# SBUF pool tags declared early in setup, with the weight tiles' allocation moved into a helper

A Trainium2 kernel in Tile, reviewed for correctness before it was run.

## The reference

~~~python
import jax, jax.numpy as jnp
from jax import lax
import numpy as np
D_MODEL = 1024
BATCH = 1
SEQ = 512
DEPTH = 2
DEC_BATCH = 1
DEC_SEQ = 512
PAST_LEN = 128
PLE_DIM = 256
GRID_W = 64
N_BRANCH = 4
BRANCH_W = D_MODEL // 2
RET_HEADS = 4
RET_QK = BRANCH_W // (2 * RET_HEADS)
RET_V = BRANCH_W // RET_HEADS
RET_CHUNK = 128
ROPE_BASE = 10000.0
NAT_HEADS = 8
NAT_HD = BRANCH_W // NAT_HEADS
NAT_WIN_ROWS = 8
NAT_WIN_COLS = 16
LRU_BLOCKS = 8
LRU_BW = BRANCH_W // LRU_BLOCKS
LRU_CONV = 4
LRU_C = 8.0
HGRN_HEADS = 4
HGRN_DK = BRANCH_W // HGRN_HEADS
HGRN_DV = BRANCH_W // HGRN_HEADS
HGRN_CHUNK = 32
EPS = 1e-6
IN_SPLIT_SIZES = (
    RET_HEADS * RET_QK, RET_HEADS * RET_QK, RET_HEADS * RET_V, BRANCH_W,
    BRANCH_W, BRANCH_W, BRANCH_W, BRANCH_W,
    BRANCH_W, BRANCH_W,
    HGRN_HEADS * HGRN_DK, HGRN_HEADS * HGRN_DK, HGRN_HEADS * HGRN_DK,
    HGRN_HEADS * HGRN_DV, BRANCH_W,
)
W_IN = sum(IN_SPLIT_SIZES)
IN_SPLIT_POINTS = tuple(int(c) for c in np.cumsum(IN_SPLIT_SIZES)[:-1])
kernel_name = 'hybrid_bidir_gated_encoder'
F32 = jnp.float32
def rms_norm(x, g):
    xf = x.astype(F32)
    y = xf * lax.rsqrt(jnp.mean(xf * xf, axis=-1, keepdims=True) + EPS)
    return (y * g.astype(F32)).astype(x.dtype)
def head_rms(o):
    return o * lax.rsqrt(jnp.mean(o * o, axis=-1, keepdims=True) + EPS)
def rev_t(a):
    return jnp.flip(a, axis=1)
def rotary(x, pos):
    half = x.shape[-1] // 2
    inv = ROPE_BASE ** (-jnp.arange(half, dtype=F32) / half)
    ang = pos[:, None] * inv[None, :]
    cos = jnp.cos(ang)[:, None, :]
    sin = jnp.sin(ang)[:, None, :]
    x1, x2 = x[..., :half], x[..., half:]
    return jnp.concatenate([x1 * cos - x2 * sin, x1 * sin + x2 * cos], axis=-1)
def retention_scan(q, k, v, log_gamma):
    B, T, H, dk = q.shape
    dv = v.shape[-1]
    C = RET_CHUNK
    N = T // C
    qc = q.reshape(B, N, C, H, dk)
    kc = k.reshape(B, N, C, H, dk)
    vc = v.reshape(B, N, C, H, dv)
    tt = jnp.arange(C, dtype=F32)
    diff = tt[:, None] - tt[None, :]
    intra = jnp.where(diff >= 0, jnp.exp(jnp.maximum(diff, 0.0)[None] * log_gamma[:, None, None]), 0.0)
    scores = jnp.einsum('bnthd,bnshd->bnhts', qc, kc) * intra
    o = jnp.einsum('bnhts,bnshv->bnthv', scores, vc)
    k_tail = jnp.exp((C - 1 - tt)[:, None] * log_gamma[None, :])
    local = jnp.einsum('bnshd,sh,bnshv->bnhdv', kc, k_tail, vc)
    chunk_decay = jnp.exp(C * log_gamma)[:, None, None]
    def step(state, loc):
        return chunk_decay * state + loc, state
    _, prev = lax.scan(step, jnp.zeros((B, H, dk, dv), F32), jnp.moveaxis(local, 1, 0))
    prev = jnp.moveaxis(prev, 0, 1)
    q_head = jnp.exp((tt + 1.0)[:, None] * log_gamma[None, :])
    o = o + jnp.einsum('bnthd,th,bnhdv->bnthv', qc, q_head, prev)
    return o.reshape(B, T, H, dv)
def retention_branch(q, k, v, decay_logit):
    B, T, _ = q.shape
    pos = jnp.arange(T, dtype=F32)
    qh = rotary(q.astype(F32).reshape(B, T, RET_HEADS, RET_QK), pos)
    kh = rotary(k.astype(F32).reshape(B, T, RET_HEADS, RET_QK), pos) * (RET_QK ** -0.5)
    vh = v.astype(F32).reshape(B, T, RET_HEADS, RET_V)
    log_gamma = jax.nn.log_sigmoid(decay_logit.astype(F32))
    o = retention_scan(qh, kh, vh, log_gamma[0]) + rev_t(
        retention_scan(rev_t(qh), rev_t(kh), rev_t(vh), log_gamma[1]))
    return head_rms(o).reshape(B, T, BRANCH_W).astype(q.dtype)
def neighbourhood_attention_branch(q, k, v, rpb):
    B, T, _ = q.shape
    rows = T // GRID_W
    wr = min(NAT_WIN_ROWS, rows)
    n_cb = GRID_W // NAT_WIN_COLS
    kw = 2 * NAT_WIN_COLS
    grid = (B, rows, GRID_W, NAT_HEADS, NAT_HD)
    qg = (q * (NAT_HD ** -0.5)).reshape(B, rows, n_cb, NAT_WIN_COLS, NAT_HEADS, NAT_HD)
    kg = k.reshape(grid)
    vg = v.reshape(grid)
    qcols = jnp.arange(GRID_W).reshape(n_cb, NAT_WIN_COLS)
    kstart = jnp.clip(jnp.arange(n_cb) * NAT_WIN_COLS - NAT_WIN_COLS // 2, 0, GRID_W - kw)
    kcols = kstart[:, None] + jnp.arange(kw)
    wstart = jnp.clip(qcols - NAT_WIN_COLS // 2, 0, GRID_W - NAT_WIN_COLS)
    col_ok = (kcols[:, None, :] >= wstart[..., None]) & (kcols[:, None, :] < wstart[..., None] + NAT_WIN_COLS)
    dc_idx = jnp.clip(kcols[:, None, :] - qcols[..., None] + NAT_WIN_COLS - 1, 0, 2 * NAT_WIN_COLS - 2)
    rpb = rpb.astype(F32)
    def row_block(r):
        rs = jnp.clip(r - wr // 2, 0, rows - wr)
        kb = lax.dynamic_slice_in_dim(kg, rs, wr, axis=1)[:, :, kcols]
        vb = lax.dynamic_slice_in_dim(vg, rs, wr, axis=1)[:, :, kcols]
        qr = qg[:, r]
        s = jnp.einsum('bjqhd,bwjkhd->bhjqwk', qr, kb).astype(F32)
        dr_idx = rs + jnp.arange(wr) - r + NAT_WIN_ROWS - 1
        bias = rpb[:, dr_idx[:, None, None, None], dc_idx[None]]
        bias = bias.transpose(0, 2, 3, 1, 4)
        s = jnp.where(col_ok[:, :, None, :], s + bias, -jnp.inf)
        p = jax.nn.softmax(s, axis=(-2, -1)).astype(vb.dtype)
        return jnp.einsum('bhjqwk,bwjkhd->bjqhd', p, vb)
    o = lax.map(row_block, jnp.arange(rows))
    return jnp.moveaxis(o, 0, 1).reshape(B, T, BRANCH_W).astype(q.dtype)
def rg_lru(xc, wa, ba, wx, bx, lam, reverse):
    B, T, W = xc.shape
    xb = xc.reshape(B, T, LRU_BLOCKS, LRU_BW)
    r = jax.nn.sigmoid(jnp.einsum('btnj,njk->btnk', xb, wa.astype(F32)).reshape(B, T, W) + ba.astype(F32))
    i = jax.nn.sigmoid(jnp.einsum('btnj,njk->btnk', xb, wx.astype(F32)).reshape(B, T, W) + bx.astype(F32))
    log_a = -LRU_C * r * jax.nn.softplus(-lam.astype(F32))
    a = jnp.exp(log_a)
    b = jnp.sqrt(-jnp.expm1(2.0 * log_a)) * (i * xc)
    def combine(e1, e2):
        a1, b1 = e1
        a2, b2 = e2
        return a1 * a2, a2 * b1 + b2
    _, h = lax.associative_scan(combine, (a, b), axis=1, reverse=reverse)
    return h
def rglru_branch(xin, conv_w, conv_b, wa, ba, wx, bx, lam):
    C = xin.shape[-1]
    xc = lax.conv_general_dilated(
        xin.astype(F32), conv_w.astype(F32)[:, None, :], window_strides=(1,),
        padding=[(LRU_CONV // 2, LRU_CONV - 1 - LRU_CONV // 2)],
        dimension_numbers=('NWC', 'WIO', 'NWC'), feature_group_count=C) + conv_b.astype(F32)
    h = rg_lru(xc, wa[0], ba[0], wx[0], bx[0], lam[0], False) + rg_lru(xc, wa[1], ba[1], wx[1], bx[1], lam[1], True)
    return h.astype(xin.dtype)
def gla_chunk(q, k, v, log_f):
    B, T, H, dk = q.shape
    dv = v.shape[-1]
    C = HGRN_CHUNK
    N = T // C
    def chunks(a):
        return jnp.moveaxis(a.reshape(B, N, C, H, a.shape[-1]), 1, 0)
    causal = jnp.tril(jnp.ones((C, C), bool))[None, :, :, None, None]
    def step(S, inp):
        qn, kn, vn, gn = inp
        b = jnp.cumsum(gn, axis=1)
        o_inter = jnp.einsum('bthk,bhkv->bthv', qn * jnp.exp(b), S)
        diff = b[:, :, None] - b[:, None, :]
        dec = jnp.exp(jnp.where(causal, diff, -jnp.inf))
        att = jnp.einsum('btshk,bshk->bhts', qn[:, :, None] * dec, kn)
        o_intra = jnp.einsum('bhts,bshv->bthv', att, vn)
        b_last = b[:, -1]
        S = jnp.exp(b_last)[..., None] * S + jnp.einsum('bshk,bshv->bhkv', kn * jnp.exp(b_last[:, None] - b), vn)
        return S, o_inter + o_intra
    _, o = lax.scan(step, jnp.zeros((B, H, dk, dv), F32), (chunks(q), chunks(k), chunks(v), chunks(log_f)))
    return jnp.moveaxis(o, 0, 1).reshape(B, T, H, dv)
def hgrn2_branch(q, f_fwd, f_bwd, i, lb, gain):
    B, T, _ = q.shape
    kshape = (B, T, HGRN_HEADS, HGRN_DK)
    qh = jax.nn.silu(q.astype(F32)).reshape(kshape)
    vh = i.astype(F32).reshape(B, T, HGRN_HEADS, HGRN_DV)
    def gates(zf, lb_d):
        f = lb_d + (1.0 - lb_d) * jax.nn.sigmoid(zf.astype(F32))
        return (1.0 - f).reshape(kshape), jnp.log(f).reshape(kshape)
    k_f, g_f = gates(f_fwd, lb[0])
    k_b, g_b = gates(f_bwd, lb[1])
    o = gla_chunk(qh, k_f, vh, g_f) + rev_t(gla_chunk(rev_t(qh), rev_t(k_b), rev_t(vh), rev_t(g_b)))
    o = head_rms(o) * gain.astype(F32).reshape(HGRN_HEADS, HGRN_DV)
    return o.reshape(B, T, BRANCH_W).astype(q.dtype)
def hgrn_lower_bounds(logits):
    sm = jax.nn.softmax(logits.astype(F32), axis=0)
    return jnp.cumsum(sm, axis=0) - sm[0:1]
def mixer_layer(x, p_l, g_mix, w_in_l, ret_logit, rpb, conv_w, conv_b, wa, ba, wx, bx, lam, lb, hgrn_gain,
                w_br, w_mg, w_o, g_ple, w_pg, w_pp):
    h = rms_norm(x, g_mix)
    z = h @ w_in_l
    (rq, rk, rv, rg, nq, nk, nv, ng, lx, lg, hq, hff, hfb, hi, hg) = jnp.split(z, IN_SPLIT_POINTS, axis=-1)
    branches = (
        retention_branch(rq, rk, rv, ret_logit) * jax.nn.silu(rg),
        neighbourhood_attention_branch(nq, nk, nv, rpb) * jax.nn.silu(ng),
        rglru_branch(lx, conv_w, conv_b, wa, ba, wx, bx, lam) * jax.nn.silu(lg),
        hgrn2_branch(hq, hff, hfb, hi, lb, hgrn_gain) * jax.nn.silu(hg),
    )
    merged = jax.nn.sigmoid(h @ w_mg[0]) * (branches[0] @ w_br[0])
    for j in range(1, N_BRANCH):
        merged = merged + jax.nn.sigmoid(h @ w_mg[j]) * (branches[j] @ w_br[j])
    x = x + merged @ w_o
    gate = jax.nn.sigmoid(rms_norm(x, g_ple) @ w_pg)
    return x + gate * (p_l.astype(x.dtype) @ w_pp)
def encoder(x, p, lb_all, weights):
    (norm_mix, w_in, ret_decay_logit, nat_rpb, lru_conv_w, lru_conv_b, lru_wa, lru_ba, lru_wx, lru_bx,
     lru_lambda, hgrn_norm, w_branch, w_merge, w_out, ple_norm, w_ple_gate, w_ple_proj, final_norm) = weights
    for l in range(DEPTH):
        x = mixer_layer(x, p[l], norm_mix[l], w_in[l], ret_decay_logit[l], nat_rpb[l], lru_conv_w[l], lru_conv_b[l],
                        lru_wa[l], lru_ba[l], lru_wx[l], lru_bx[l], lru_lambda[l], lb_all[l], hgrn_norm[l],
                        w_branch[l], w_merge[l], w_out[l], ple_norm[l], w_ple_gate[l], w_ple_proj[l])
    return rms_norm(x, final_norm)
def setup_inputs(seed: int = 0) -> dict:
    key = jax.random.key(seed)
    ks = jax.random.split(key, 24)
    def nrm(k, shape, scale):
        return jax.random.normal(k, shape, F32) * scale
    ret_base = jnp.asarray(np.log(2.0 ** (5.0 + np.arange(RET_HEADS)) - 1.0), F32)
    a_c = jax.random.uniform(ks[14], (DEPTH, 2, BRANCH_W), F32, 0.9, 0.999)
    a = a_c ** (1.0 / LRU_C)
    return {
        'x_prompt': nrm(ks[0], (BATCH, SEQ, D_MODEL), 1.0),
        'x_sample': nrm(ks[1], (DEC_BATCH, DEC_SEQ, D_MODEL), 1.0),
        'p_prompt': nrm(ks[2], (DEPTH, BATCH, SEQ, PLE_DIM), 1.0),
        'p_sample': nrm(ks[3], (DEPTH, DEC_BATCH, DEC_SEQ, PLE_DIM), 1.0),
        'norm_mix': 1.0 + nrm(ks[4], (DEPTH, D_MODEL), 0.05),
        'w_in': nrm(ks[5], (DEPTH, D_MODEL, W_IN), D_MODEL ** -0.5),
        'ret_decay_logit': ret_base + nrm(ks[6], (DEPTH, 2, RET_HEADS), 0.05),
        'nat_rpb': nrm(ks[7], (DEPTH, NAT_HEADS, 2 * NAT_WIN_ROWS - 1, 2 * NAT_WIN_COLS - 1), 0.02),
        'lru_conv_w': nrm(ks[8], (DEPTH, LRU_CONV, BRANCH_W), LRU_CONV ** -0.5),
        'lru_conv_b': nrm(ks[9], (DEPTH, BRANCH_W), 0.02),
        'lru_wa': nrm(ks[10], (DEPTH, 2, LRU_BLOCKS, LRU_BW, LRU_BW), LRU_BW ** -0.5),
        'lru_ba': nrm(ks[11], (DEPTH, 2, BRANCH_W), 0.02),
        'lru_wx': nrm(ks[12], (DEPTH, 2, LRU_BLOCKS, LRU_BW, LRU_BW), LRU_BW ** -0.5),
        'lru_bx': nrm(ks[13], (DEPTH, 2, BRANCH_W), 0.02),
        'lru_lambda': jnp.log(a) - jnp.log1p(-a),
        'hgrn_lb_logits': nrm(ks[15], (DEPTH, 2, HGRN_HEADS * HGRN_DK), 0.5),
        'hgrn_norm': 1.0 + nrm(ks[16], (DEPTH, HGRN_HEADS * HGRN_DV), 0.05),
        'w_branch': nrm(ks[17], (DEPTH, N_BRANCH, BRANCH_W, D_MODEL), BRANCH_W ** -0.5),
        'w_merge': nrm(ks[18], (DEPTH, N_BRANCH, D_MODEL, D_MODEL), D_MODEL ** -0.5),
        'w_out': nrm(ks[19], (DEPTH, D_MODEL, D_MODEL), D_MODEL ** -0.5),
        'ple_norm': 1.0 + nrm(ks[20], (DEPTH, D_MODEL), 0.05),
        'w_ple_gate': nrm(ks[21], (DEPTH, D_MODEL, D_MODEL), D_MODEL ** -0.5),
        'w_ple_proj': nrm(ks[22], (DEPTH, PLE_DIM, D_MODEL), PLE_DIM ** -0.5),
        'final_norm': 1.0 + nrm(ks[23], (D_MODEL,), 0.05),
    }
def reference(x_prompt, x_sample, p_prompt, p_sample, norm_mix, w_in, ret_decay_logit, nat_rpb, lru_conv_w,
              lru_conv_b, lru_wa, lru_ba, lru_wx, lru_bx, lru_lambda, hgrn_lb_logits, hgrn_norm, w_branch,
              w_merge, w_out, ple_norm, w_ple_gate, w_ple_proj, final_norm):
    lb_all = hgrn_lower_bounds(hgrn_lb_logits)
    weights = (norm_mix, w_in, ret_decay_logit, nat_rpb, lru_conv_w, lru_conv_b, lru_wa, lru_ba, lru_wx, lru_bx,
               lru_lambda, hgrn_norm, w_branch, w_merge, w_out, ple_norm, w_ple_gate, w_ple_proj, final_norm)
    y_prompt = encoder(x_prompt, p_prompt, lb_all, weights)
    y_sample = encoder(x_sample, p_sample, lb_all, weights)
    return (y_prompt, y_sample)
_drawn_inputs = setup_inputs
def setup_inputs(seed=0):
    import zlib
    import numpy as np
    out = dict(_drawn_inputs(seed))
    spreads = {}
    factors = {'nat_rpb': 64.0,
     'lru_ba': 40.745,
     'lru_bx': 28.798,
     'hgrn_lb_logits': 5.213,
     'hgrn_norm': 3.181,
     'ple_norm': 4.987}
    for name, (base, spread) in spreads.items():
        noise = np.random.default_rng([zlib.crc32(name.encode()), seed]).standard_normal(out[name].shape)
        drawn = base * np.exp(spread * noise) if base else spread * noise
        out[name] = __import__('jax').numpy.asarray(drawn.astype(out[name].dtype))
    for name, factor in factors.items():
        out[name] = (out[name] * factor).astype(out[name].dtype)
    return out
~~~

## The kernel before

This version passed the check below.

Parts that the change does not touch are left out, as marked.

~~~python
import itertools
from contextlib import ExitStack
import numpy as np
import concourse.bass as bass
import concourse.tile as tile
from concourse import bacc, mybir
from concourse.bass_utils import run_bass_kernel_spmd
F32 = mybir.dt.float32
F32R = mybir.dt.float32r
U8 = mybir.dt.uint8
AF = mybir.ActivationFunctionType
ALU = mybir.AluOpType
AX = mybir.AxisListType
PSUM = bass.MemoryType.PSUM
DRAM = bass.MemoryType.DRAM
P = 128
T = 512
DM = 1024
KD = 8
DEPTH = 2
EPS = 1e-6
END = object()
SPLIT = np.cumsum([0, 256, 256, 512, 512, 512, 512, 512, 512, 512, 512, 512, 512, 512, 512, 512])
(C_RQ, C_RK, C_RV, C_RG, C_NQ, C_NK, C_NV, C_NG, C_LX, C_LG, C_HQ, C_HFF, C_HFB, C_HI, C_HG) = [
    int(c) for c in SPLIT[:-1]]
def unit_list():
    u = []
    for q in range(4):
        u.append(("v", C_HI, q))
    for n in range(4):
        for base in (C_HQ, C_HFF, C_HFB, C_HG):
            u.append(("z", base + 128 * n))
    for q in range(4):
        u.append(("v", C_RV, q))
    for base, n in ((C_RQ, 2), (C_RK, 2), (C_RG, 4)):
        for i in range(n):
            u.append(("z", base + 128 * i))
    for j in (3, 0, 1, 2):
        if j == 0:
            for q in range(4):
                u.append(("v", C_NV, q))
            for base in (C_NQ, C_NK, C_NG):
                for i in range(4):
                    u.append(("z", base + 128 * i))
        if j == 1:
            for base in (C_LX, C_LG):
                for i in range(4):
                    u.append(("z", base + 128 * i))
        for mp in range(4):
            u.append(("br", j, mp))
            u.append(("mg", j, 2 * mp))
            u.append(("mg", j, 2 * mp + 1))
    for m in range(8):
        u.append(("wo", m))
    for i in range(2):
        u.append(("pp", i))
    for m in range(8):
        u.append(("pg", m))
    return u
UNITS = unit_list()
UIDX = {u: i for i, u in enumerate(UNITS)}
NU = len(UNITS)
VOFF = {}
_n = 0
for _l in range(DEPTH):
    for _name, _w in (("mix", 8), ("ple", 8), ("gain", 4), ("cw", 16), ("cb", 4), ("ba", 8), ("bx", 8)):
        VOFF[(_name, _l)] = _n
        _n += _w
VOFF["fin"] = _n
_n += 8
VOFF["sp"] = _n
_n += 40
VOFF["lb"] = _n
_n += 16
NVEC = _n
class Trunk:
    def __init__(self, ctx, tc, io, order, dbg=None):
        self.tc = tc
        self.nc = tc.nc
        self.io = io
        self.order = order
        self.dbg = dbg or {}
        self.sb = ctx.enter_context(tc.tile_pool(name="sb", bufs=1))
        self.ps = ctx.enter_context(tc.tile_pool(name="ps", bufs=1, space=PSUM))
        self.dr = ctx.enter_context(tc.tile_pool(name="dr", bufs=1, space=DRAM))
    def s2(self, name, dt=F32):
        return self.sb.tile([P, T], dt, tag="s2", name=name, bufs=13)
    def k4(self, name, dt=F32):
        return self.sb.tile([P, 2, T], dt, tag="k4", name=name, bufs=14)
    def flat(self, name, w):
        return self.k4(name)[:].rearrange("p a t -> p (a t)")[:, 0:w]
    def b8(self, name, dt=F32):
        return self.sb.tile([P, 4, T], dt, tag="b8", name=name, bufs=5)
    def m2(self, name):
        return self.sb.tile([P, T], F32, tag="m2", name=name, bufs=8)
    def tiny(self, name, w=4):
        return self.sb.tile([P, w], F32, tag=f"tiny{w}", name=name, bufs=4)
    def mm(self, name):
        return self.ps.tile([P, T], F32, tag="mm", name=name, bufs=4)
    def co(self, name):
        return self.ps.tile([P, T], F32, tag="co", name=name, bufs=4)
    @staticmethod
    def view(t, off, dims):
        ap = t[:] if not isinstance(t, bass.AP) else t
        return bass.AP(ap.tensor, ap.offset + off, [list(ap.ap[0])] + [list(d) for d in dims])
    def const(self, name, shape, src):
        t = self.sb.tile(shape, F32, tag=name, name=name)
        self.nc.sync.dma_start(out=t, in_=src)
        return t
    def setup(self):
        nc, sb, io = self.nc, self.sb, self.io
        self.vec = self.const("vec", [P, NVEC], io["vec"])
        self.hh = sb.tile([P, KD, T], F32R, tag="hh", name="hh")
        self.hl = sb.tile([P, KD, T], F32R, tag="hl", name="hl")
        self.R = [sb.tile([P, 16], F32, tag=f"R{g}", name=f"R{g}") for g in range(2)]
        self.ones = sb.tile([P, 1], F32, tag="ones", name="ones")
        nc.vector.memset(self.ones, 1.0)
        self.onesr = sb.tile([P, P], F32R, tag="onesr", name="onesr")
        nc.scalar.activation(self.onesr, self.ones[:].to_broadcast([P, P]), AF.Copy)
        self.mhalf = sb.tile([P, 16], F32, tag="mhalf", name="mhalf")
        nc.vector.memset(self.mhalf, -0.5)
    def levels(self):
        lv = self.flat("lvf", 5 * P).rearrange("p (a t) -> p a t", t=P)
        self.nc.sync.dma_start(out=lv, in_=self.io["lvl"])
        self.lvl = self.sb.tile([P, 5, P], U8, tag="lvl", name="lvl")
        self.nc.gpsimd.tensor_copy(self.lvl, lv)
        yield
    def parameters(self):
        nc, sb, io = self.nc, self.sb, self.io
        V = nc.vector
        vec = self.vec
        def keep(name, w):
            return sb.tile([P, w], F32, tag=name, name=name)
        scratch = self.s2("scr")
        used = iter(range(0, T, 40))
        def temp():
            return scratch[:, (o := next(used)):o + 40]
        x = vec[:, VOFF["sp"]:VOFF["sp"] + 40]
        sp = self.sp = keep("spv", 40)
        ax, u, s, q = [temp() for _ in range(4)]
        V.tensor_scalar(out=ax, in0=x, scalar1=-1.0, scalar2=None, op0=ALU.mult)
        V.tensor_tensor(out=ax, in0=ax, in1=x, op=ALU.max)
        nc.scalar.activation(u, ax, AF.Exp, scale=-1.0)
        V.tensor_scalar_add(s, u, 2.0)
        V.reciprocal(s, s)
        V.tensor_mul(s, s, u)
        V.tensor_mul(u, s, s)
        V.tensor_scalar(out=q, in0=u, scalar1=2.0 / 17.0, scalar2=None, op0=ALU.mult)
        for n in range(7, 0, -1):
            V.scalar_tensor_tensor(out=q, in0=q, scalar=2.0 / (2 * n + 1), in1=u, op0=ALU.add, op1=ALU.mult)
        V.scalar_tensor_tensor(out=q, in0=q, scalar=2.0, in1=s, op0=ALU.add, op1=ALU.mult)
        V.tensor_scalar(out=sp, in0=x, scalar1=-1.0, scalar2=0.0, op0=ALU.mult, op1=ALU.max)
        V.tensor_add(sp, sp, q)
        self.cA = keep("cA", 16)
        V.tensor_scalar(out=self.cA, in0=sp[:, 0:16], scalar1=-4.0, scalar2=None, op0=ALU.mult)
        self.lgam = keep("lgam", 24)
        V.tensor_scalar(out=self.lgam, in0=sp[:, 16:40], scalar1=-1.0, scalar2=None, op0=ALU.mult)
        self.kdec = keep("kdec", 16)
        ktab = temp()[:, 0:16]
        nc.sync.dma_start(out=ktab, in_=io["ktab"])
        V.tensor_mul(self.kdec, self.lgam[:, 0:16], ktab)
        nc.scalar.activation(self.kdec, self.kdec, AF.Exp)
        self.gdec = keep("gdec", 8)
        nc.scalar.activation(self.gdec, self.lgam[:, 16:24], AF.Exp, scale=128.0)
        lo = VOFF["lb"]
        a0, a1 = vec[:, lo:lo + 8], vec[:, lo + 8:lo + 16]
        mx, e0, e1, rs = [temp()[:, 0:8] for _ in range(4)]
        lb = temp()
        V.tensor_tensor(out=mx, in0=a0, in1=a1, op=ALU.max)
        V.tensor_sub(e0, a0, mx)
        V.tensor_sub(e1, a1, mx)
        nc.scalar.activation(e0, e0, AF.Exp)
        nc.scalar.activation(e1, e1, AF.Exp)
        V.tensor_add(rs, e0, e1)
        V.reciprocal(rs, rs)
        V.tensor_mul(e0, e0, rs)
        V.tensor_mul(e1, e1, rs)
        V.tensor_sub(lb[:, 0:8], e0, e0)
        V.tensor_add(mx, e0, e1)
        V.tensor_sub(lb[:, 8:16], mx, e0)
        self.fa, self.fb, self.ka, self.nka = keep("fa", 16), keep("fb", 16), keep("ka", 16), keep("nka", 16)
        V.tensor_scalar(out=self.fa, in0=lb[:, 0:16], scalar1=-0.5, scalar2=0.5, op0=ALU.mult, op1=ALU.add)
        V.tensor_scalar(out=self.fb, in0=lb[:, 0:16], scalar1=0.5, scalar2=0.5, op0=ALU.mult, op1=ALU.add)
        V.tensor_scalar(out=self.ka, in0=self.fa, scalar1=0.5, scalar2=None, op0=ALU.mult)
        V.tensor_scalar(out=self.nka, in0=self.fa, scalar1=-0.5, scalar2=None, op0=ALU.mult)
        self.hb = keep("hbias", 32)
        for l in range(DEPTH):
            o = VOFF[("ba", l)]
            V.tensor_scalar(out=self.hb[:, 16 * l:16 * l + 16], in0=vec[:, o:o + 16], scalar1=0.5, scalar2=None,
                            op0=ALU.mult)
        yield
    def vcol(self, name, l, i):
        o = (VOFF[name] if l is None else VOFF[(name, l)]) + i
        return self.vec[:, o:o + 1]
    def split(self, src, hi, lo, scale=1.0, eng=None):
        nc = self.nc
        nc.scalar.activation(hi, src, AF.Copy, scale=scale)
        if scale == 1.0:
            (eng or nc.vector).tensor_sub(lo, src, hi.bitcast(F32))
        else:
            nc.vector.scalar_tensor_tensor(out=lo, in0=src, scalar=scale, in1=hi.bitcast(F32), op0=ALU.mult,
                                           op1=ALU.subtract)
    def weights(self, l, unit, eng=None):
        if (l, unit) in self.ahead:
            return self.ahead.pop((l, unit))
        nc, sb = self.nc, self.sb
        i = UIDX[unit]
        raw = sb.tile([P, DM], F32, tag="wr", name=f"wr{i}", bufs=2)
        nc.sync.dma_start(out=raw, in_=self.io["wu"][l, i])
        hi = sb.tile([P, DM], F32R, tag="wh", name=f"wh{i}", bufs=3)
        lo = sb.tile([P, DM], F32R, tag="wl", name=f"wl{i}", bufs=3)
        self.split(raw, hi[:], lo[:], eng=eng)
        return hi, lo
    def mm3(self, out, wh, wl, xh, xl, start, stop):
        t = self.nc.tensor
        t.matmul(out, lhsT=wh, rhs=xh, start=start, stop=False)
        t.matmul(out, lhsT=wh, rhs=xl, start=False, stop=False)
        t.matmul(out, lhsT=wl, rhs=xh, start=False, stop=stop)
    def ztile(self, l, unit, xh=None, xl=None, bank=None):
        wh, wl = self.weights(l, unit)
        ps = (bank or self.mm)("z")
        for k in range(KD):
            h, lo = (self.hh[:, k], self.hl[:, k]) if xh is None else (xh[k], xl[k])
            c = slice(128 * k, 128 * k + 128)
            self.mm3(ps, wh[:, c], wl[:, c], h, lo, k == 0, k == KD - 1)
            if k == KD // 2 - 1:
                yield
        return ps
    def vproj(self, l, base, out, scaled=False):
        ps = [self.mm(f"v{c}") for c in range(4)]
        for q in range(4):
            wh, wl = self.weights(l, ("v", base, q))
            for kk in range(2):
                k = 2 * q + kk
                w = slice(512 * kk, 512 * kk + 512)
                for c in range(4):
                    t = slice(128 * c, 128 * c + 128)
                    self.mm3(ps[c], self.hh[:, k, t], self.hl[:, k, t], wh[:, w], wl[:, w], k == 0, k == KD - 1)
                if k < KD - 1:
                    yield
        V = self.b8("V")
        for c in range(4):
            self.nc.scalar.activation(V[:, c], ps[c], AF.Copy, scale=self.col[:, c:c + 1] if scaled else 1.0)
        out["V"] = V
        yield
    def halves(self, t):
        hi, lo = self.s2("sh", F32R), self.s2("sl", F32R)
        self.split(t[:], hi[:], lo[:])
        return hi, lo
    def rtok(self, sq, n, r):
        nc = self.nc
        c = self.co("ss")
        for i, x in enumerate(sq):
            nc.tensor.matmul(c, lhsT=self.onesr, rhs=x, start=i == 0, stop=i == 1)
        s = self.s2("st")
        nc.vector.transpose(s, c)
        ms = self.tiny("ms", 16)
        nc.vector.tensor_scalar(out=ms, in0=s[:].rearrange("p (b t) -> p b t", t=32)[:, :, 0], scalar1=1.0 / n,
                                scalar2=EPS, op0=ALU.mult, op1=ALU.add)
        nc.gpsimd.tensor_tensor(out=r, in0=ms, in1=self.mhalf, op=ALU.pow)
    def rfull(self, r):
        t = self.s2("rf")
        self.nc.vector.transpose(t[:].rearrange("p (b t) -> p b t", t=32), r[:].unsqueeze(2).to_broadcast([P, 16, 32]))
        return t
    def sumsq(self, acc, x, first, eng=None):
        nc = self.nc
        if first:
            nc.scalar.activation(acc, x, AF.Square)
        else:
            s = self.s2("sq")
            nc.scalar.activation(s, x, AF.Square)
            (eng or nc.gpsimd).tensor_tensor(out=acc, in0=acc, in1=s, op=ALU.add)
    def whole(self, gen):
        try:
            while True:
                next(gen)
        except StopIteration as e:
            return e.value
    def silu2(self, l, unit, name):
        nc = self.nc
        ps = self.whole(self.ztile(l, unit, bank=self.co))
        th = self.s2("th")
        nc.scalar.activation(th, ps, AF.Tanh, scale=0.5)
        g = self.s2(name)
        nc.vector.scalar_tensor_tensor(out=g, in0=th, scalar=1.0, in1=ps, op0=ALU.add, op1=ALU.mult)
        return g
    def finish_head(self, o, gate, gain, name, out):
        nc = self.nc
        sq = self.s2("osq")
        nc.scalar.activation(sq, o, AF.Square)
        sq = self.halves(sq)
        t = self.s2("ot")
        if gain is None:
            nc.vector.tensor_mul(t, o, gate)
        else:
            nc.vector.scalar_tensor_tensor(out=t, in0=o, scalar=gain, in1=gate, op0=ALU.mult, op1=ALU.mult)
        yield
        yield
        r = self.tiny("rt", 16)
        self.rtok(sq, P, r)
        nc.vector.tensor_mul(t, t, self.rfull(r))
        out.append(self.out_pair(t, name))
        yield
    def out_pair(self, t, name):
        b = self.k4("bo" + name, F32R)
        self.split(t, b[:, 0], b[:, 1], 0.5)
        return b
    def x_src(self, g, l, m):
        return self.io["xT"][g, m] if l == 0 else self.x1[g][m]
    def norm_input(self, g):
        acc = self.s2("acc")
        for m in range(8):
            x = self.s2("xin")
            self.nc.sync.dma_start(out=x, in_=self.io["xT"][g, m])
            self.sumsq(acc, x, m == 0)
            yield
        yield
        acc = self.halves(acc)
        for _ in range(3):
            yield
        self.rtok(acc, DM, self.R[g])
        yield
    def start(self, g, l):
        nc = self.nc
        x = []
        for m in range(8):
            x.append(self.m2("x"))
            nc.sync.dma_start(out=x[m], in_=self.io["xT"][g, m])
            if m in (1, 3):
                u = (l, ("v", C_NV, m // 2))
                self.ahead[u] = self.weights(*u, nc.gpsimd if m == 3 else None)
        self.ident = self.const("ident", [P, P], self.io["ident"])
        self.cmask = self.const("cmask", [P, 3, 32], self.io["cmask"])
        acc = self.s2("acc")
        for m in range(8):
            gain, hi, lo = self.vcol("mix", l, m), self.hh[:, m], self.hl[:, m]
            nc.scalar.activation(hi, x[m], AF.Copy, scale=gain)
            nc.vector.scalar_tensor_tensor(out=lo, in0=x[m], scalar=gain, in1=hi.bitcast(F32), op0=ALU.mult,
                                           op1=ALU.subtract)
            self.sumsq(acc, x[m], m == 0, None if m % 3 == 1 else nc.vector)
        acc = self.halves(acc)
        return self.started(g, l, x, acc)
    def started(self, g, l, x, acc):
        nc = self.nc
        yield
        yield
        R = self.R[g]
        self.rtok(acc, DM, R)
        self.col = self.tiny("col")
        for i in range(4):
            nc.vector.tensor_copy(self.col[32 * i:32 * i + 32, :],
                                  R[32 * i:32 * i + 32, :].rearrange("p (c i) -> p c i", i=4)[:, :, i])
        side = self.make_h(g, l, x)
        for n in (1, 2, 1, 1, 1, 2):
            for _ in range(n):
                next(side)
            yield
    def make_h(self, g, l, kept=None):
        nc = self.nc
        r = self.rfull(self.R[g])
        for k in range(KD):
            if kept:
                x = kept[k]
            else:
                x = self.s2("xh")
                nc.sync.dma_start(out=x, in_=self.x_src(g, l, k))
            nc.vector.scalar_tensor_tensor(out=x, in0=x, scalar=self.vcol("mix", l, k), in1=r, op0=ALU.mult,
                                           op1=ALU.mult)
            self.split(x, self.hh[:, k], self.hl[:, k], eng=nc.gpsimd if kept and k % 2 else None)
            yield
    def d_proj(self, l, n, out):
        nc = self.nc
        q = self.silu2(l, ("z", C_HQ + 128 * n), "q2")
        yield
        f = self.k4("f")
        K = self.k4("K")
        for i, base in ((1, C_HFF), (0, C_HFB)):
            z = yield from self.ztile(l, ("z", base + 128 * n))
            th = self.s2("th")
            nc.scalar.activation(th, z, AF.Tanh, scale=0.5)
            c = 8 * l + 4 * (1 - i) + n
            nc.vector.tensor_scalar(out=f[:, i], in0=th, scalar1=self.fa[:, c:c + 1], scalar2=self.fb[:, c:c + 1],
                                    op0=ALU.mult, op1=ALU.add)
            nc.vector.tensor_scalar(out=K[:, 1 - i], in0=th, scalar1=self.nka[:, c:c + 1],
                                    scalar2=self.ka[:, c:c + 1], op0=ALU.mult, op1=ALU.add)
            if i == 0:
                Q = self.k4("Q")
                nc.vector.tensor_tensor(out=Q, in0=f, in1=q[:].unsqueeze(1).to_broadcast([P, 2, T]), op=ALU.mult)
                ks = self.s2("ks")
                nc.gpsimd.tensor_add(ks, K[:, 0], K[:, 1])
                kc = self.d_hat(K, 1)
            yield
        out.append((Q, f, K, q, ks, kc))
    def hat(self, t, m, b0, size):
        return self.view(t, b0, [[2 * m, size // (2 * m)], [T + m, 2], [1, m]])
    def d_hat(self, K, m):
        kc = self.s2("kc")
        self.nc.scalar.activation(self.view(kc, 0, [[2 * m, T // (2 * m)], [m, 2], [1, m]]), self.hat(K, m, 0, T),
                                  AF.Copy)
        return kc
    def d_low(self, bank, col, kf, qf):
        for b in range(16):
            r0 = 32 * (b % 4)
            self.nc.tensor.matmul(bank[r0:r0 + 32, col + 32 * (b // 4):col + 32 * (b // 4) + 32], lhsT=kf(32 * b),
                                  rhs=qf(32 * b), start=True, stop=True, tile_position=(0, r0))
    def d_core(self, l, n, st, V, out):
        Q, f, K, q, ks, kc = st[n]
        nc = self.nc
        view = self.view
        AT = self.s2("AT")
        ac = self.sb.tile([P, P], F32, tag="ac", name="ac", bufs=2)
# ... lines 412 to 466 left out
        KT = self.k4("KT")
# ... lines 468 to 473 left out
        yield
        St = self.k4("St")
        for d in range(2):
            ps = self.co("ks")
# ... lines 478 to 501 left out
    def a_proj(self, l, out):
        nc = self.nc
        yield from self.vproj(l, C_RV, out)
        cs = self.k4("cs")
        nc.sync.dma_start(out=cs[:, 0], in_=self.io["cos"])
        nc.sync.dma_start(out=cs[:, 1], in_=self.io["sin"])
        for nm, base, scale in (("q", C_RQ, 1.0), ("k", C_RK, 0.125)):
            raw = self.k4("raw")
            for i in range(2):
                z = yield from self.ztile(l, ("z", base + 128 * i))
                nc.scalar.activation(raw[:, i], z, AF.Copy, scale=scale)
                if i == 0:
                    yield
            sw = self.k4("sw")
            for b in range(4):
                nc.sync.dma_start(out=sw[32 * b:32 * b + 32], in_=raw[32 * (b ^ 1):32 * (b ^ 1) + 32])
            for i in range(2):
                nc.vector.tensor_mul(raw[:, i], raw[:, i], cs[:, 0])
                nc.gpsimd.tensor_mul(sw[:, i], sw[:, i], cs[:, 1])
                nc.vector.tensor_add(raw[:, i], raw[:, i], sw[:, i])
            out[nm] = raw
            yield
    def a_tables(self, l, out):
# ... lines 525 to 546 left out
    def a_pair(self, l, pair, st, out):
        nc = self.nc
        V, q, k, band, qd = st["V"], st["q"][:, pair], st["k"][:, pair], st["band"], st["qd"]
        chunks = "p (c t) -> p c t"
        qq, kk = self.k4("qq"), self.k4("kk")
        for e in range(2):
            for d in range(2):
# ... lines 554 to 568 left out
        S = []
# ... lines 570 to 616 left out
    def b_proj(self, l, out, scaled=False):
        nc = self.nc
        yield from self.vproj(l, C_NV, out, scaled)
        V = out["V"]
        vs = self.dr.tile([8, 64, T], F32, tag="vs", name="vs", bufs=2)
        nc.sync.dma_start(out=vs[:].rearrange("(c a) b f -> (a b) c f", a=2), in_=V)
        vsrc = []
        for b, ks in enumerate((0, 8, 24, 32)):
            if b % 2 == 0:
                t = self.b8("vb")
            for hf in range(2):
                nc.sync.dma_start(out=t[:, 2 * (b % 2) + hf], in_=vs[4 * hf:4 * hf + 4, ks:ks + 32, :])
            vsrc.append([t[:, 2 * (b % 2)], t[:, 2 * (b % 2) + 1]])
        out["v"] = vsrc
    def b_qk(self, l, pair, base):
        z = self.whole(self.ztile(l, ("z", base + 128 * pair), bank=self.co))
        t = self.k4("nqk", F32R)
        hi, lo = t[:, 0], t[:, 1]
        if base == C_NQ:
            hi, lo = [x.rearrange("p (b r i) -> p r b i", b=4, i=16) for x in (hi, lo)]
            z = z[:].rearrange("p (r b i) -> p r b i", b=4, i=16)
        self.split(z, hi, lo)
        return t
    def b_soft(self, l, h, q, k):
        nc = self.nc
        run = self.s2("run")
        nc.sync.dma_start(out=run[:, 0:489], in_=bass.AP(self.io["rpb"].tensor, (8 * l + h) * 945,
                                                         [[63, 8], [1, 16], [1, 489]]))
        bm = self.k4("bm")[:].rearrange("p a (b t) -> p (a b) t", t=256)
        for ty, off in ((0, 16), (1, 8), (2, 0)):
            nc.gpsimd.tensor_tensor(out=bm[:, ty].rearrange("p (r j) -> p r j", j=32),
# ... lines 648 to 652 left out
        S = self.k4("S")
# ... lines 654 to 728 left out
    def c_proj(self, l, out):
        nc = self.nc
        X = self.b8("X")
# ... lines 732 to 742 left out
    def c_tile(self, l, t, X, out):
        nc = self.nc
        xc = X[:, t]
        raw = self.s2("cw")
        for b in range(2):
            nc.sync.dma_start(out=raw[64 * b:64 * b + 64, 0:256].rearrange("p (g i) -> p g i", i=64),
                              in_=self.io["lru"][l, b, :, t::4])
        ops = self.b8("cx", F32R)
        wh, wl, xh, xl = [ops[:, i] for i in range(4)]
        nc.gpsimd.memset(ops[:, 0:2].bitcast(F32), 0.0)
        blocks = "p (g i) -> p g i"
        for b in range(2):
            r = slice(64 * b, 64 * b + 64)
            dst = [x[r].rearrange(blocks, i=P)[:, :, r] for x in (wh, wl)]
            self.split(raw[r, 0:256].rearrange(blocks, i=64), dst[0], dst[1])
        self.split(xc, xh, xl)
        yield
        u, a, ix = self.k4("cu"), self.k4("ca"), self.k4("ci")
        for d in range(2):
            c = 4 * d + t
            pq = []
            for gt in range(2):
                ps = self.co("cg")
                w = slice(256 * d + 128 * gt, 256 * d + 128 * gt + 128)
                self.mm3(ps, wh[:, w], wl[:, w], xh, xl, True, True)
                pq.append(ps)
            tr, ti = self.s2("tr"), self.s2("ti")
# ... lines 770 to 790 left out
    def merge(self, l, j, bo, first, last):
        nc = self.nc
        for mp in range(4):
            wh, wl = self.weights(l, ("br", j, mp))
            pj = []
            for i in range(2):
                ps = self.mm("bp")
                for k in range(4):
                    c = slice(512 * i + 128 * k, 512 * i + 128 * k + 128)
                    self.mm3(ps, wh[:, c], wl[:, c], bo[k][:, 0], bo[k][:, 1], k == 0, k == 3)
                pj.append(ps)
                yield
            for i in range(2):
# ... lines 804 to 807 left out
                if first:
                    self.mg[m] = self.m2("mg")
                    dst = self.mg[m]
                else:
# ... lines 812 to 815 left out
                if last:
                    t = self.k4("mhl", F32R)
                    self.split(self.mg[m], t[:, 0], t[:, 1], 0.5)
                    self.mhl[m] = t
                yield
    def w_out(self, g, l, out):
# ... lines 822 to 825 left out
        for m in range(8):
            z = yield from self.ztile(l, ("wo", m), xh, xl)
            xo = self.s2("xo")
            nc.sync.dma_start(out=xo, in_=self.x_src(g, l, m))
            x = self.m2("x")
            nc.vector.tensor_add(x, z, xo)
            out["x"].append(x)
            if m % 4 == 0:
                hi, lo = self.b8("h2h", F32R), self.b8("h2l", F32R)
            hi_, lo_ = hi[:, m % 4], lo[:, m % 4]
            gain = self.vcol("ple", l, m)
            nc.scalar.activation(hi_, x, AF.Copy, scale=gain)
# ... lines 838 to 842 left out
    def p_load(self, g, l, st):
        nc = self.nc
        st["p"] = []
        for k in range(2):
            pt = self.s2("pin")
            nc.sync.dma_start(out=pt, in_=self.io["pT"][g, l, k])
            t = self.k4("pl", F32R)
            self.split(pt, t[:, 0], t[:, 1])
            st["p"].append(t)
    def ple(self, g, l, st):
# ... lines 853 to 856 left out
        for i in range(2):
            wh, wl = self.weights(l, ("pp", i))
            for m in range(4):
                ps = self.mm("pp")
                for k in range(2):
                    c = slice(256 * m + 128 * k, 256 * m + 128 * k + 128)
                    self.mm3(ps, wh[:, c], wl[:, c], pl[k][:, 0], pl[k][:, 1], k == 0, k == 1)
                if m % 2 == 0:
                    t = self.k4("ppo")
                    pp += [t[:, 0], t[:, 1]]
                nc.scalar.activation(pp[4 * i + m], ps, AF.Copy)
            yield
        rt = self.tiny("rt", 16)
        self.rtok(sq, DM, rt)
        r = self.rfull(rt)
        acc = self.s2("acc")
        for m in range(8):
            z = yield from self.ztile(l, ("pg", m), [h for h, _ in st["h"]], [lo for _, lo in st["h"]])
            th = self.s2("th")
            nc.vector.tensor_mul(th, z, r)
# ... lines 877 to 880 left out
            if l < DEPTH - 1:
                self.x1[g][m] = self.dr.tile([P, T], F32, tag=f"x{g}_{m}", name=f"x{g}_{m}")
# ... lines 883 to 887 left out
    def close(self, g, l, st):
        nc = self.nc
        if l < DEPTH - 1:
            self.rtok(st["acc2"], DM, self.R[g])
        else:
            r = self.tiny("rt", 16)
            self.rtok(st["acc2"], DM, r)
            r = self.rfull(r)
            for m in range(8):
# ... lines 897 to 982 left out
def _arrays(w):
# ... lines 984 to 986 left out
    a["pT"] = np.stack([w["p_prompt"][:, 0].transpose(0, 2, 1), w["p_sample"][:, 0].transpose(0, 2, 1)]).reshape(
        2, DEPTH, 2, P, T)
    wu = np.empty((DEPTH, NU, P, DM), f)
    for l in range(DEPTH):
        for i, u in enumerate(UNITS):
            wu[l, i] = _pack_unit(w, l, u).reshape(P, DM)
    a["wu"] = wu
    vec = np.zeros((P, NVEC), f)
# ... lines 995 to 1020 left out
    a["cos"] = np.tile(cos, (4, 1))
# ... lines 1022 to 1034 left out
def build(nc, arrays, order=((0, 0), (1, 0), (0, 1), (1, 1)), dbg=()):
    io = {k: nc.dram_tensor(k, v.shape, mybir.dt.from_np(v.dtype), kind="ExternalInput").ap()
          for k, v in arrays.items()}
    io["yT"] = nc.dram_tensor("yT", (2, 8, P, T), F32, kind="ExternalOutput").ap()
    d = {k: nc.dram_tensor("dbg" + k, (4, 2, P, T), F32, kind="ExternalOutput").ap() for k in dbg}
    with tile.TileContext(nc) as tc:
        with ExitStack() as ctx:
            with tc.manual_schedule(engines={mybir.EngineType.PE}):
                Trunk(ctx, tc, io, list(order), d).run()
def kernel(**inputs):
# ... lines 1045 to 1048 left out
    r = run_bass_kernel_spmd(nc, [arrays], core_ids=[0])
    y = r.results[0]["yT"].reshape(2, DM, T)
    return (np.ascontiguousarray(y[0].T)[None], np.ascontiguousarray(y[1].T)[None])
~~~

## The change

The change fixes the order in which the large shared SBUF tags enter the pool. Directly after the constant vector, `setup` names one tile of each of `m2`, `wr`, `wh`, `wl`, `s2`, `b8` and `k4`, so these tags come ahead of `hh`, `hl` and the small odd-sized constants. So that the weight tags have a single definition, the three `sb.tile` calls of `weights` move into `weight_tiles`, which `setup` calls too. The arithmetic and the instruction stream are meant to stay as they were.

~~~diff
--- before.py
+++ after.py
@@ -109,8 +109,13 @@
         return t
     def setup(self):
         nc, sb, io = self.nc, self.sb, self.io
         self.vec = self.const("vec", [P, NVEC], io["vec"])
+        self.m2("lay")
+        self.weight_tiles("lay")
+        self.s2("lay")
+        self.b8("lay")
+        self.k4("lay")
         self.hh = sb.tile([P, KD, T], F32R, tag="hh", name="hh")
         self.hl = sb.tile([P, KD, T], F32R, tag="hl", name="hl")
         self.R = [sb.tile([P, 16], F32, tag=f"R{g}", name=f"R{g}") for g in range(2)]
         self.ones = sb.tile([P, 1], F32, tag="ones", name="ones")
@@ -199,17 +204,20 @@
             (eng or nc.vector).tensor_sub(lo, src, hi.bitcast(F32))
         else:
             nc.vector.scalar_tensor_tensor(out=lo, in0=src, scalar=scale, in1=hi.bitcast(F32), op0=ALU.mult,
                                            op1=ALU.subtract)
+    def weight_tiles(self, i):
+        sb = self.sb
+        return (sb.tile([P, DM], F32, tag="wr", name=f"wr{i}", bufs=2),
+                sb.tile([P, DM], F32R, tag="wh", name=f"wh{i}", bufs=3),
+                sb.tile([P, DM], F32R, tag="wl", name=f"wl{i}", bufs=3))
     def weights(self, l, unit, eng=None):
         if (l, unit) in self.ahead:
             return self.ahead.pop((l, unit))
-        nc, sb = self.nc, self.sb
+        nc = self.nc
         i = UIDX[unit]
-        raw = sb.tile([P, DM], F32, tag="wr", name=f"wr{i}", bufs=2)
+        raw, hi, lo = self.weight_tiles(i)
         nc.sync.dma_start(out=raw, in_=self.io["wu"][l, i])
-        hi = sb.tile([P, DM], F32R, tag="wh", name=f"wh{i}", bufs=3)
-        lo = sb.tile([P, DM], F32R, tag="wl", name=f"wl{i}", bufs=3)
         self.split(raw, hi[:], lo[:], eng=eng)
         return hi, lo
     def mm3(self, out, wh, wl, xh, xl, start, stop):
         t = self.nc.tensor
~~~

## The check

The check is the build for the chip, then a run in the instruction-level simulator with its race detector on. The run must end, and the outputs must be finite and agree with the reference within bounds. The ways it can end:

A. it passes
B. a data race: two accesses to the same memory (SBUF, PSUM or DRAM) that nothing orders, a PSUM bank conflict among them
C. a semaphore race: a wait that different increments can meet, or an increment or clear that is not ordered with a wait and can change what the wait sees
D. deadlock or hang: instructions wait on each other for ever, whether the build finds the cycle, the simulator stops, or the run times out
E. NaN or inf turns up in an output or on the way
F. wrong values: finite, but they differ from the reference by more than the check allows
G. a read of memory that was never written or still holds another tile's data, or an access out of bounds
H. the build refuses the kernel: no space, an operand or instruction that the hardware rules do not allow, or a check of the builder such as low-precision accumulation
I. the chip stops the program with an error

## The review, before the run

**Placeholder tiles and slots.** This is the largest risk. `self.m2("lay")`, `self.weight_tiles("lay")`, `self.s2("lay")`, `self.b8("lay")` and `self.k4("lay")` create seven tiles whose handles are dropped. No instruction writes or reads them.

If each held a slot for good, the kernel would deadlock. `m2` has `bufs=8`, and `start` keeps eight `x` tiles live at once (`x.append(self.m2("x"))` for `m in range(8)`, all read later by `make_h`). Seven free slots would stop the eighth load. Tile gives a slot at the first write, however, and these tiles have none. They therefore take nothing from the 8 of `m2`, 13 of `s2`, 14 of `k4`, 5 of `b8`, 2 of `wr` or 3 each of `wh` and `wl`. With no accessor, their release has nothing to wait for.

What remains is whether the builder objects to a tile that is declared and never touched. Nothing in the code shows such a check, and this is the place that deserves the least trust.

**Order inside `weights`.** Before, `hi` and `lo` were declared after the DMA into `raw`; now all three are declared before it. The first writes keep their order: `dma_start(out=raw, ...)`, then the ScalarE copy into `hi`, then the subtraction into `lo`, both in `split`. Slot order follows the writes, so the rotation over 2, 3 and 3 buffers is unchanged. The look-ahead in `start` (`self.ahead[u] = self.weights(...)` at m = 1 and 3) still holds two of three `wh`/`wl` pairs, as before.

**Python state.** `weight_tiles` uses only `self.sb`, made in `__init__`, so `setup` can call it early. It does not go through `weights`, so it neither touches `self.ahead` nor issues a DMA. The shortened `nc = self.nc` in `weights` is enough, because `sb` is not used there any more. `i = UIDX[unit]` still yields the same names.

**Shapes, dtypes and names.** The placeholders go through the same helpers and have the same shapes as the real tiles, so no tag's maximum grows. `k4`, `b8` and `s2` start as F32 while later tiles are F32R; both are four bytes, and the passing version already mixed them under one tag. The name `lay` recurs under several tags. Names already repeat freely, such as eight tiles `x`, many `th`, and `ks` in both the SBUF and PSUM pools.

**Space.** Per partition: `s2` 13×2 = 26 KiB, `k4` 14×4 = 56, `b8` 5×8 = 40, `m2` 8×2 = 16, weights 8+12+12 = 32, `hh` and `hl` 32. That is 202 KiB. The Trainium skill's SBUF page gives about 208 KiB usable on trn2, so about 6 KiB is left for the small tags. That is tight, but no tag and no buffer is added, and the sum is that of the version that built. Only the order differs. Placing tags of 2 KiB multiples after the 704-byte `vec` (176 columns) cannot cost more than small padding.

**Effects of new addresses.** An access running past its tile would now meet a different neighbour. The widest visible hand-built view, `hat`, ends at b0 + size + T − 1, which is 2T − 1 for `hat(K, m, 0, T)`, inside a `k4` tile. The `rpb` load ends at 7·63 + 15 + 488 = 944 of 945 elements and is a DRAM address anyway. Start partitions do not move, so quadrant and PE tile positions are unchanged. All tiles are four-byte types except `lvl`, so element alignment holds.

**PSUM, semaphores and numerics.** `mm` and `co` keep four banks each, and no matmul flag or order changes. Tile derives the waits from the same accesses. No value is computed differently, and no placeholder is read, so there is no uninitialised read.

Chances: A 0.88, B 0.01, C 0.01, D 0.03, E 0.005, F 0.01, G 0.015, H 0.035, I 0.005.

Forecast: A

## The result

The version passed the check. It also gave the right result on a Trainium2 chip.

## Which parts matter

Each of these was run through the same check:

- the change without its part at lines 113 to 113 (from `self.hh = sb.tile([P, KD, T], F32R, tag="hh", name="hh")`) of the kernel before: passed the check
- the change without its part at lines 206 to 211 (from `nc, sb = self.nc, self.sb`) of the kernel before: passed the check

## Why

**The placeholder tiles.** In `setup`, `self.m2("lay")`, `self.weight_tiles("lay")`, `self.s2("lay")`, `self.b8("lay")` and `self.k4("lay")` declare seven tiles and drop the handles. Tile gives a slot at a tile's first write, and none of these tiles is ever written. All 8 slots of `m2`, 13 of `s2`, 14 of `k4`, 5 of `b8`, 2 of `wr` and 3 each of `wh` and `wl` therefore stay free for real work.

The `m2` count is the sharpest. `start` fills a list with `x.append(self.m2("x"))` for eight values of `m`, and `make_h` reads all eight later. A placeholder kept alive by a write in `setup` and a read late in the kernel would leave seven slots, and the eighth load would wait on it. That variant was not run.

**No read of empty memory.** The handles reach no instruction, so there is nothing to read. A placeholder used as an operand before a write would most likely be caught.

**The order inside `weights`.** The line `raw, hi, lo = self.weight_tiles(i)` now declares all three tiles before the DMA. Their first writes keep the old order: `nc.sync.dma_start(out=raw, ...)`, then the ScalarE copy into `hi`, then the subtraction into `lo`. The waits come from those accesses, so reading gives no cause for them to change. The run without the part at lines 206 to 211 keeps the old declarations in `weights` beside the placeholders, and it passed. Declaring `hi` and `lo` before or after the DMA made no difference to whether the check passed.

**The helper.** `weight_tiles` needs only `self.sb`, which `__init__` makes. It issues no DMA and does not touch `self.ahead`. Calling `self.weights` from `setup` instead would first meet `self.ahead`, which the printed part of `setup` does not create, and then `UIDX`, which holds no unit `"lay"`. That variant was not run. The run without the part at line 113 uses the helper with no placeholders, and it passed too.

**Space.** The placeholders go through the helpers that the real tiles use, so shapes and `bufs` match. The large tags hold 26 + 56 + 40 + 16 + 32 + 32 = 202 KiB per partition, as before. The Trainium skill's SBUF page puts the usable size at about 208 KiB on trn2. A placeholder of twice the width under `k4` would raise that tag from 56 to 112 KiB and could not fit. That variant was not run.

**What stays open.** No run prints the addresses, so it is not shown that the layout moved at all, nor where each tag now lies. Whether the change gains any speed is not shown either. Lines left out of the listing cannot be checked by reading; for them the passing runs stand in.

## On a chip

The result states that this version also gave the right output on a Trainium2 chip, so the usual gap between a simulator pass and a chip run is closed for the inputs used. Nothing shown settles other inputs or the speed of the new layout.

## The review in hindsight

The review forecast A, and A is what happened. The deciding step was its first one: "Tile gives a slot at the first write, however, and these tiles have none." It set that rule against the tightest real count, eight live `x` tiles in a tag of eight, and so closed the deadlock that a count of `tile()` calls would have suggested.

Its second useful step was to follow first writes rather than declarations in `weights`: "Slot order follows the writes". The run that keeps the old declarations agrees with it.

The place it trusted least, a builder check against a tile that is never touched, had no line of code to close it. The passing build did that. It took the layout's padding as small without counting the small tags one by one, but it tied the space question to the earlier build with the same tags and sizes, which was enough. No real flaw shows.

## What to carry to other kernels

When a change declares tiles it never uses, look for their first write: under Tile a slot is taken there, so a tile without a write leaves every slot of its tag free. Check that such a tile has the shape and `bufs` of the real ones, since the largest tile sets the size of a tag. When declarations move, compare the order of first writes before and after; if it differs, the rotation of slots may differ too.
